# A change to a kernel

A Trainium2 kernel in raw Bass. Each change is traced through the code before it is run; then its result is given, and at the end why.

## The inputs

From the reference program:

~~~python
D_MODEL = 1024
BATCH = 1
SEQ = 128
DEPTH = 2
DEC_BATCH = 1
DEC_SEQ = 512
PAST_LEN = 128
GRID_W = 64
HEAD_DIM = 64
N_HEADS = 8
N_KV_HEADS = 2
ATTN_WIDTH = N_HEADS * HEAD_DIM
KV_WIDTH = N_KV_HEADS * HEAD_DIM
POOL_WIDTH = D_MODEL - ATTN_WIDTH
POOL_WINDOWS = (2, 4, 8, 16)
N_POOL_GROUPS = 4
POOL_GROUP_DIM = POOL_WIDTH // N_POOL_GROUPS
IN_WIDTH = ATTN_WIDTH + 2 * KV_WIDTH + POOL_WIDTH
D_FF = 2816
CONV_WIDTH = 3
Q_BLOCK = 128
ROPE_THETA = 10000.0
EPS = 1e-6
N_MOD = 6
kernel_name = 'hybrid_attn_pool_diffusion_trunk'
_drawn_inputs = setup_inputs
def setup_inputs(seed: int = 0) -> dict:
    key = jax.random.key(seed)
    ks = jax.random.split(key, 24)
    nrm = jax.random.normal
    f32 = jnp.float32
    d = D_MODEL
    return {
        'x_prompt': nrm(ks[0], (BATCH, SEQ, d), f32),
        'x_sample': nrm(ks[1], (DEC_BATCH, DEC_SEQ, d), f32),
        'cache_k': nrm(ks[2], (DEC_BATCH, DEPTH, PAST_LEN, N_KV_HEADS, HEAD_DIM), f32),
        'cache_v': nrm(ks[3], (DEC_BATCH, DEPTH, PAST_LEN, N_KV_HEADS, HEAD_DIM), f32),
        'c': nrm(ks[4], (DEC_BATCH, d), f32),
        'c_ctx': nrm(ks[5], (d,), f32),
        'w_mod': nrm(ks[6], (DEPTH, d, N_MOD * d), f32) * (0.5 * d ** -0.5),
        'b_mod': nrm(ks[7], (DEPTH, N_MOD * d), f32) * 0.01,
        'norm1_g': 1.0 + 0.05 * nrm(ks[8], (DEPTH, d), f32),
        'w_in': nrm(ks[9], (DEPTH, d, IN_WIDTH), f32) * d ** -0.5,
        'q_norm_g': 1.0 + 0.05 * nrm(ks[10], (DEPTH, HEAD_DIM), f32),
        'k_norm_g': 1.0 + 0.05 * nrm(ks[11], (DEPTH, HEAD_DIM), f32),
        'w_pool': nrm(ks[12], (DEPTH, N_POOL_GROUPS, POOL_GROUP_DIM, POOL_GROUP_DIM), f32) * POOL_GROUP_DIM ** -0.5,
        'pool_scale': 1.0 + 0.05 * nrm(ks[13], (DEPTH, POOL_WIDTH), f32),
        'w_out': nrm(ks[14], (DEPTH, d, d), f32) * d ** -0.5,
        'norm2_g': 1.0 + 0.05 * nrm(ks[15], (DEPTH, d), f32),
        'w_up': nrm(ks[16], (DEPTH, d, 2 * D_FF), f32) * d ** -0.5,
        'conv_w': nrm(ks[17], (DEPTH, CONV_WIDTH, 2 * D_FF), f32) * CONV_WIDTH ** -0.5,
        'conv_b': nrm(ks[18], (DEPTH, 2 * D_FF), f32) * 0.01,
        'w_down': nrm(ks[19], (DEPTH, D_FF, d), f32) * D_FF ** -0.5,
        'final_norm_g': 1.0 + 0.05 * nrm(ks[20], (d,), f32),
    }
def setup_inputs(seed=0):
    import zlib
    import numpy as np
    out = dict(_drawn_inputs(seed))
    spreads = {}
    factors = {'cache_k': 8.0,
     'cache_v': 6.665,
     'b_mod': 3.696,
     'q_norm_g': 8.0,
     'pool_scale': 3.926,
     'conv_b': 8.0}
    for name, (base, spread) in spreads.items():
        noise = np.random.default_rng([zlib.crc32(name.encode()), seed]).standard_normal(out[name].shape)
        drawn = base * np.exp(spread * noise) if base else spread * noise
        out[name] = __import__('jax').numpy.asarray(drawn.astype(out[name].dtype))
    for name, factor in factors.items():
        out[name] = (out[name] * factor).astype(out[name].dtype)
    return out
~~~

## The kernel

This version passes the check below. Parts that the changes do not touch are left out, as marked.

~~~python
from contextlib import ExitStack
import numpy as np
import concourse.bass as bass
from concourse import mybir
F32 = mybir.dt.float32
F32R = mybir.dt.float32r
ALU = mybir.AluOpType
ACT = mybir.ActivationFunctionType
AX_X = mybir.AxisListType.X
P = 128
HALF = P // 2
QUAD = 32
# ... lines 13 to 16 left out
PAD = max(WINDOWS) // 2
def ds(start, size):
    return bass.ds(start, size)
def shape_constants(n_prompt, n_sample, head_dim):
    ident = np.eye(P, dtype=np.float32)
# ... lines 22 to 38 left out
    return np.concatenate([
        ident, block, ones, np.cos(angle), (np.sin(angle) * sign),
        np.broadcast_to(edges.reshape(1, -1), (P, edges.size)), fold], axis=1).astype(np.float32)
def build(nc, x_prompt, x_sample, cache_k, cache_v, c, c_ctx, w_mod, b_mod, norm1_g, w_in,
          q_norm_g, k_norm_g, w_pool, pool_scale, w_out, norm2_g, w_up, conv_w, conv_b,
          w_down, final_norm_g, consts, y_prompt, y_sample, new_k, new_v):
    DEPTH, D, IN_WIDTH = w_in.shape
    TP, TS = x_prompt.shape[1], x_sample.shape[1]
    T = TP + TS
    HALF_T = T // 2
    PAST = cache_k.shape[2]
    HD = cache_k.shape[4]
    KV = cache_k.shape[3] * HD
    NPOOL = w_pool.shape[1]
    AW = D - NPOOL * P
    NH = AW // HD
    GRP = NH // cache_k.shape[3]
    FF = w_down.shape[1]
    NK = D // P
    NT = T // P
    NQ = AW // P
    NF = FF // P
    NG = 2
    FG = NF // NG
    N_MOD = 6
    SCALE = float(HD) ** -0.5
    assert TP == P and TS % P == 0 and KV == P and PAST == P and NF % NG == 0 and HALF_T % 2 == 0
    SEG = ((0, 0, TP), (1, TP, T))
# ... lines 67 to 74 stand in the diff
        return L * PER_LAYER
    def tile_out(L):
        return tile_in(L) + N_IN
    def tile_up(L, g):
        return tile_out(L) + N_OUT + g * PER_GROUP
    def tile_down(L, g):
        return tile_up(L, g) + 2 * FG
    THIRD = [t + 2 for L in range(DEPTH) for t in (tile_in(L), tile_up(L, 0))]
    BLOCKS = [1, 0] + list(range(2, NT))
    UNITS = [(b, h) for b in BLOCKS for h in range(NH)]
    NU = len(UNITS)
    with ExitStack() as ctx:
        def sb(name, shape, dt=F32, at=ctx):
            return at.enter_context(nc.sbuf_tensor(name, shape, dt))
        def sem(name):
            return ctx.enter_context(nc.semaphore(name))
# ... lines 91 to 99 left out
        ident, head_ones, ones = (cst[:, i * P:(i + 1) * P] for i in range(3))
        cos, sin = (cst[:, 3 * P + i * TS:3 * P + (i + 1) * TS] for i in range(2))
# ... lines 102 to 108 left out
        wp = sb("wp", [P, NPOOL, P])
        past = sb("past", [P, 2, P])
        val = sb("val", [P, NT, P])
        k_out = sb("k_out", [P, P])
        sq = sb("sq", [P, 2, T])
        ssum = sb("ssum", [P, T])
        v_feat = sb("v_feat", [P, T])
# ... lines 116 to 119 left out
        with ExitStack() as inputs:
            in_hi = sb("in_hi", [P, NK, T], F32R, at=inputs)
            in_lo = sb("in_lo", [P, NK, T], F32R, at=inputs)
# ... lines 123 to 130 left out
            with ExitStack() as own:
# ... lines 132 to 140 left out
                U_P, U_S = PAD, TP + 2 * PAD
# ... lines 142 to 154 left out
        pair = [ctx.enter_context(nc.psum_tensor(f"pair{i}", [P, 2 * 512], F32)) for i in range(4)]
        LIN0 = 512 - HALF_T
        lin = [pair[i][:, LIN0:LIN0 + T] for i in range(4)]
        MODP = 832
        V_BMOD, V_CONVB, V_N1, V_N2, V_PS, V_QG, V_KG = (0, 0), (0, 48), (0, 92), (0, 100), (0, 108), (0, 112), (0, 113)
        V_TAP = ((1, 0), (1, NF * 2), (2, 0))
        V_FIN = (2, 44)
        N_ROWS = (114, 88, 52)
        assert 2 * NF == 44 and NK == 8
        def v(L, place, i, n=1):
            return vec[:, L, place[0], ds(place[1] + i, n)]
# ... lines 166 to 172 left out
        s_lin, s_free = sem("lin_done"), sem("lin_free")
        s_gain, s_mfirst = sem("gain_ready"), sem("first_used")
        s_mraw = [sem(f"mod_loaded{i}") for i in range(2)]
        s_macc, s_mred, s_mod = sem("mod_accumulated"), sem("mod_reduced"), sem("mod_ready")
# ... lines 177 to 183 left out
        s_vf, s_vt, s_val, s_pkt, s_pk = sem("v_copied"), sem("v_transposed"), sem("values_ready"), sem("past_transposed"), sem("past_key_ready")
        s_kt, s_kout = sem("new_key_transposed"), sem("new_key_copied")
        s_past, s_wp = sem("past_loaded"), sem("w_pool_loaded")
        s_out = sem("outputs_written")
        s_upad, s_u, s_tree, s_tstep, s_pooled = sem("pads_cleared"), sem("u_ready"), sem("window_sums"), sem("tree_step"), sem("pooled")
        s_pm, s_phi, s_plo = sem("pool_mixed"), sem("pool_hi"), sem("pool_lo")
# ... lines 190 to 192 left out
        s_pt, s_pte, s_o, s_ohi, s_olo = sem("prob_transposed"), sem("prob_t_ready"), sem("head_done"), sem("o_hi"), sem("o_lo")
# ... lines 194 to 199 left out
        w_up_v = [w_up[L].rearrange("(k p) n -> p k n", p=P) for L in range(DEPTH)]
        w_down_v = [w_down[L].rearrange("(k p) n -> p k n", p=P) for L in range(DEPTH)]
        def unit(C, k):
            return (C - 2) * NK + k
        def mlp_chunks(L, g):
            first = L * N_MOD + 5 + 3 * g
# ... lines 206 to 211 stand in the diff
            return rq[:, sign, at:at + 1]
        def up_result(g, j, s):
            return lin[2 + s if g == 0 and isinstance(j, int) and j == 1 else s]
        def e_of(n):
            return E_TILE.index(n) if n in E_TILE else None
        def upd_out(L):
# ... lines 218 to 221 left out
        def _(sp):
# ... lines 223 to 226 left out
            def load_mod(C, k, s):
                if C is None:
# ... lines 229 to 237 left out
            def load_in(L, n):
                load_w(tile_in(L) + n, n % 2, w_in_v[L][:, :, IN_COLUMN[n]:IN_COLUMN[n] + P], NK)
            def load_out(L, m):
                load_w(tile_out(L) + m, m % 2, w_out_v[L][:, :, m * P:(m + 1) * P], NK)
            sp.dma_start(ident, consts[:, 0:P]).then_inc(s_const0, 16)
# ... lines 243 to 259 left out
            sp.dma_start(xin[:, 1:NT, :], x_sample[0].rearrange("(t p) d -> p t d", p=P)).then_inc(s_x, 16)
# ... lines 261 to 267 left out
            for L in range(DEPTH):
                if L > 0:
                    sp.wait_ge(s_o, L * NU)
                sp.dma_start(past[:, 0, :], cache_k[0, L].rearrange("t h d -> t (h d)")).then_inc(s_past, 16)
                sp.dma_start(past[:, 1, :], cache_v[0, L].rearrange("t h d -> t (h d)")).then_inc(s_past, 16)
                sp.dma_start(wp[:, :, :], w_pool[L].rearrange("g c d -> c g d")).then_inc(s_wp, 16)
# ... lines 274 to 305 left out
                for g in range(NG):
                    A, B, C = mlp_chunks(L, g)
# ... lines 308 to 338 left out
            for b in range(NT):
                sp.wait_ge(s_yn, b + 1)
                dst = y_prompt[0] if b == 0 else y_sample[0, (b - 1) * P:b * P, :]
                sp.dma_start(dst, yout[:, b, :]).then_inc(s_out, 16)
            sp.wait_ge(s_out, 16 * (NT + 2 * DEPTH))
        @block.gpsimd
        def _(pool):
# ... lines 346 to 363 left out
            for L in range(DEPTH):
                if L > 0:
                    pool.wait_ge(s_lin, tile_in(L))
# ... lines 367 to 376 left out
                for g in range(NPOOL):
                    pool.wait_ge(s_u, 2 * (L * NPOOL + g + 1))
                    src, lo, hi = u[:, g, :], 0, U_W
                    for r in range(g + 1):
# ... lines 381 to 383 left out
                        if r == 0 and L * NPOOL + g > 0:
                            pool.wait_ge(s_pooled, L * NPOOL + g)
# ... lines 386 to 392 left out
                    for s, (at, n) in enumerate(((U_P, TP), (U_S, TS))):
                        for e_, a0 in enumerate((at, at + n - PAD)):
                            pool.tensor_tensor(src[:, a0:a0 + PAD], src[:, a0:a0 + PAD], edge[:, g, s, e_, :],
                                               ALU.mult).then_inc(s_tree, 1)
                for e in range(NE):
                    E = L * NE + e
# ... lines 399 to 402 left out
                    pool.tensor_tensor(rope[:, 1, :], rope[:, 0, :], sin, ALU.mult).then_inc(s_rp, 1)
                    pool.tensor_tensor(tgt, tgt, cos, ALU.mult).then_inc(s_rp, 1)
# ... lines 405 to 409 left out
                for g in range(NG):
                    def gate(j, L=L, g=g):
# ... lines 412 to 414 left out
                        pool.tensor_tensor(silu_a[:, :], silu_a[:, :], conv[:, 1, :], ALU.mult).then_inc(s_act, 1)
# ... lines 416 to 418 left out
                        pool.tensor_tensor(act_lo[:, j, :], silu_a[:, :], act_hi[:, j, :].bitcast(F32),
                                           ALU.subtract).then_inc(s_alo, 1)
# ... lines 421 to 426 left out
        def _(act_e):
            def hi(n, s, nk):
# ... lines 429 to 431 left out
                act_e.activation(w_hi[:, s, 0:nk, :], w_raw[:, s, 0:nk, :], ACT.Copy).then_inc(s_whi, 1)
            def slot_loads(n, s):
                return n // 2 + 1 if isinstance(n, int) else (n - s) // 2 + 1
            def hi_third(n, nk, w):
                act_e.wait_ge(s_raw[0], 16 * slot_loads(n, 0))
                act_e.activation(w[:, 0:nk, :], w_raw[:, 0, 0:nk, :], ACT.Copy).then_inc(s_whi, 1)
            def hi_at(base, i, s, nk):
                act_e.wait_ge(s_raw[s], 16 * (i + (base // 2 + 1)))
                act_e.wait_ge(s_lin, 2 * i + (base + s - 1))
                act_e.activation(w_hi[:, s, 0:nk, :], w_raw[:, s, 0:nk, :], ACT.Copy).then_inc(s_whi, 1)
# ... lines 442 to 448 left out
            def std(i):
                act_e.wait_ge(s_stat, i + 1)
                act_e.activation(rtok[:, :], pair[3][:, 0:NT], ACT.Sqrt, bias=eps[:, 0:1], scale=1.0 / D).then_inc(s_sd, 1)
            def norm(i, L, which):
                std(i)
                act_e.wait_ge(s_mod, L * N_MOD + 3 * which + 1)
# ... lines 455 to 460 left out
            act_e.activation(cond[:, :, :].rearrange("p a b -> p (a b)"), pair[2][0:P, 0:2 * NK], ACT.Silu).then_inc(s_cond, 1)
# ... lines 462 to 466 left out
            for k in range(NK):
                act_e.wait_ge(s_xt, k + 1)
                act_e.activation(x[:, k, :], pair[2 + k % 2][:, 0:T], ACT.Copy).then_inc(s_xe, 1)
# ... lines 470 to 476 left out
            for L in range(DEPTH):
                norm(2 * L, L, 0)
                hi_third(tile_in(L) + 2, NK, w_third_in)
                def k_std():
                    act_e.wait_ge(s_qst, L * NE + 1)
                    act_e.activation(k_rstd[:, :], lin[3], ACT.Sqrt, bias=eps[:, 0:1], scale=1.0 / HD).then_inc(s_qsd, 1)
                def q_std():
                    act_e.wait_ge(s_qst, (L + 1) * NE)
                    act_e.activation(rq[:, 0, :], pair[3][:, 0:NQ * NT * 2], ACT.Sqrt, bias=eps[:, 1:2],
                                     scale=1.0 / (HD * SCALE ** 2)).then_inc(s_qsd, 1)
                def q_hi(e):
                    act_e.wait_ge(s_qk, L * NE + e + 1)
                    for i in range(2):
                        a = i * HALF
                        act_e.activation(q_st[a:a + HALF, 2 * (e - 1) + i, :], qk[a:a + HALF, e % 3, :],
                                         ACT.Copy).then_inc(s_qs_hi, 1)
                for n in range(N_IN):
                    N = tile_in(L) + n
                    act_e.wait_ge(s_lin, N + 1)
                    e = e_of(n)
                    if e is not None:
                        E = L * NE + e
# ... lines 499 to 502 left out
                        act_e.activation(sq[:, E % 2, :], lin[n % 2], ACT.Square).then_inc(s_qsq, 1)
                        if e == 3:
                            act_e.wait_ge(s_kn, L + 1)
                        elif e > 3:
                            act_e.wait_ge(s_qs, 2 * (L * NQ + e - 3))
                        if e == 0:
                            act_e.activation(qk[:, 0, :], lin[n % 2], ACT.Copy).then_inc(s_free, 1)
                        else:
                            act_e.activation(qk[:, e % 3, :], lin[n % 2], ACT.Copy, scale=v(L, V_QG, 0)).then_inc(s_free, 1)
                    elif n == IN_V:
# ... lines 513 to 530 stand in the diff
                            for a in (g * HALF, (1 - g) * HALF):
# ... lines 532 to 556 stand in the diff
                            act_e.wait_ge(s_pt, un - 2)
                        act_e.activation(prob[i % 3][:, 0:nkeys], lin[i % 2][:, 0:nkeys], ACT.Exp,
                                         bias=small[:, i % 3, 0:1], scale=rq_of(0, i),
                                         accum_out=small[:, i % 3, 1:2]).then_inc(s_exp, 1)
                    if 2 <= i < NU + 2:
                        j = i - 2
                        nkeys = P if UNITS[j][0] == 0 else T
                        act_e.wait_ge(s_pt, L * NU + j + 1)
# ... lines 565 to 570 stand in the diff
                        act_e.wait_ge(s_o, L * NU + (pos + 1) * NH)
                        act_e.activation(in_hi[:, 0:NQ, b * P:(b + 1) * P], o_bank(pos), ACT.Copy).then_inc(s_ohi, 1)
                up = tile_up(L, 0)
                out = tile_out(L)
                for m in range(N_OUT):
                    N = out + m
                    act_e.wait_ge(s_lin, N + 1)
# ... lines 578 to 580 left out
                act_e.preload_act_table(ACT.Silu)
                for g in range(NG):
                    def up_iter(j, nxt, nk, L=L, g=g):
                        n = (L * NG + g) * FG + j
                        base = tile_up(L, g)
                        for s in range(2):
# ... lines 587 to 592 left out
                            act_e.activation(conv[:, s, :], up_result(g, j, s), ACT.Identity, bias=v(L, V_CONVB, s * NF + g * FG + j),
                                             scale=v(L, V_TAP[1], s * NF + g * FG + j)).then_inc(s_ctr, 1)
# ... lines 595 to 612 left out
                    for m in range(NK):
# ... lines 614 to 617 left out
                        if g == NG - 1:
                            squares(2 * L + 2, upd_down(L, g) + m + 1, m)
                            if L == DEPTH - 1:
                                if m >= 2:
                                    act_e.wait_ge(s_yt, m - 1)
                                act_e.activation(yf[:, m % 2, :], x[:, m, :], ACT.Copy,
                                                 scale=v(0, V_FIN, m)).then_inc(s_y, 1)
            std(2 * DEPTH)
        @block.vector
        def _(dve):
            def y_copy(m):
                dve.wait_ge(s_yt, m + 1)
                dve.tensor_copy(yout[:, :, m * P:(m + 1) * P],
                                pair[2 + m % 2][:, 0:T].rearrange("p (t c) -> p t c", t=NT)).then_inc(s_ye, 1)
            def o_low(L, pos):
                b = BLOCKS[pos]
                dve.wait_ge(s_ohi, L * NT + pos + 1)
                dve.tensor_tensor(in_lo[:, 0:NQ, b * P:(b + 1) * P], o_bank(pos),
                                  in_hi[:, 0:NQ, b * P:(b + 1) * P].bitcast(F32), ALU.subtract).then_inc(s_olo, 1)
            def lo(n, s, nk):
                dve.wait_ge(s_whi, n + 1)
                if isinstance(n, int) and n in THIRD:
                    dve.wait_ge(s_lin, n - 1)
                    w = w_third_in if n % PER_LAYER == 2 else w_third
                    dve.tensor_tensor(w_lo[:, s, 0:nk, :], w_raw[:, s, 0:nk, :], w[:, 0:nk, :].bitcast(F32),
                                      ALU.subtract).then_inc(s_wlo, 1)
                    return
                dve.tensor_tensor(w_lo[:, s, 0:nk, :], w_raw[:, s, 0:nk, :], w_hi[:, s, 0:nk, :].bitcast(F32),
                                  ALU.subtract).then_inc(s_wlo, 1)
# ... lines 647 to 651 left out
            def mod_unit_at(C, k, s, half, first, conds=(0, 1)):
# ... lines 653 to 657 left out
                for ci in conds:
                    if first:
                        dve.tensor_scalar(mod_acc[:, ci, :], mod_raw[:, s, :], cond[:, ci, 0:1], None,
                                          ALU.mult).then_inc(s_macc, 1)
                    else:
                        dve.wait_ge(s_macc, 2 * k + (2 * unit(C, 0) + ci - 1))
                        dve.scalar_tensor_tensor(out=mod_acc[:, ci, :], in0=mod_raw[:, s, :],
                                                 scalar=cond[:, ci, ds(k, 1)], in1=mod_acc[:, ci, :],
                                                 op0=ALU.mult, op1=ALU.add).then_inc(s_macc, 1)
# ... lines 667 to 675 left out
            def mod_finish(C):
                if C is None:
                    return
                L, ch = C // N_MOD, C % N_MOD
                if C < 2:
                    dve.wait_ge(s_mfirst, NK)
                    for ci in range(2):
                        sums = pair[C][:, :].rearrange("p (j i r) -> p i j r", j=NK, i=2)[:, ci, :, 0]
                        ins = dve.tensor_tensor(mod[:, L, ch, ci, :], sums, v(L, V_BMOD, ch * NK, NK), ALU.add)
                else:
                    dve.wait_ge(s_mred, C - 1)
                    for r in range(P // QUAD):
                        rows_ = slice(r * QUAD, (r + 1) * QUAD)
                        sums = pair[2][rows_, MODP:MODP + 2 * D // QUAD].rearrange("p (i k r) -> p i k r", i=2, r=P // QUAD)
                        bias = vec[rows_, L, V_BMOD[0], V_BMOD[1] + ch * NK:V_BMOD[1] + (ch + 1) * NK]
                        ins = dve.tensor_tensor(mod[rows_, L, ch, :, :], sums[:, :, :, r],
                                                bias.rearrange("p (o k) -> p o k", o=1).to_broadcast([QUAD, 2, NK]), ALU.add)
                ins.then_inc(s_mod, 1)
                if ch % 3 == 1:
                    dve.wait_ge(s_mod, C + 1)
                    for ci in range(2):
                        ins = dve.scalar_tensor_tensor(out=gain[:, L, ch // 3, ci, :], in0=mod[:, L, ch, ci, :],
                                                       scalar=1.0, in1=v(L, (V_N1, V_N2)[ch // 3], 0, NK),
                                                       op0=ALU.add, op1=ALU.mult)
                    ins.then_inc(s_gain, 1)
            def norm(i, L, which):
# ... lines 702 to 705 left out
                for k in range(NK + 1):
                    if k < NK:
                        for ci, a, b in SEG:
                            if k >= 2:
                                dve.wait_ge(s_h, 2 * (i * NK + k - 2) + 1 + ci)
                            dve.scalar_tensor_tensor(out=norm_t[:, k % 2, a:b], in0=x[:, k, a:b],
                                                     scalar=gain[:, L, which, ci, k:k + 1], in1=lin[3][:, a:b],
                                                     op0=ALU.mult, op1=ALU.mult).then_inc(s_nt, 1)
                    if k > 0:
                        for ci, a, b in SEG:
                            dve.wait_ge(s_hhi, 2 * (i * NK + k - 1) + 1 + ci)
                            dve.scalar_tensor_tensor(out=in_lo[:, k - 1, a:b], in0=norm_t[:, (k - 1) % 2, a:b],
                                                     scalar=mod[:, L, 3 * which, ci, k - 1:k],
                                                     in1=in_hi[:, k - 1, a:b].bitcast(F32),
                                                     op0=ALU.add, op1=ALU.subtract).then_inc(s_h, 1)
# ... lines 721 to 732 left out
            for L in range(DEPTH):
                norm(2 * L, L, 0)
                def k_norm():
# ... lines 736 to 738 left out
                    dve.wait_ge(s_free, L * (N_IN - NPOOL) + 1)
                    for d, a, b in ((keys[:, 0:TP], 0, TP), (keys[:, TP + PAST:], TP, T)):
                        ins = dve.scalar_tensor_tensor(out=d, in0=qk[:, 0, a:b], scalar=v(L, V_KG, 0),
                                                       in1=k_rstd[:, a:b], op0=ALU.mult, op1=ALU.mult)
                    ins.then_inc(s_kn, 1)
                    dve.wait_ge(s_kn, L + 1)
                def q_recip():
                    dve.wait_ge(s_qsd, 2 * L + 2)
                    dve.reciprocal(rq[:, 0, :], rq[:, 0, :]).then_inc(s_qrs, 1)
                    dve.wait_ge(s_qrs, 2 * L + 2)
                    dve.tensor_scalar(rq[:, 1, :], rq[:, 0, :], -1.0, None, ALU.mult).then_inc(s_nrq, 1)
                def shuffle(e):
                    E = L * NE + e
                    if e > 0:
                        dve.wait_ge(s_free, L * (N_IN - NPOOL) + E_TILE[e] - IN_K + 1)
                    if E > 0:
                        dve.wait_ge(s_rp, 2 * E)
                    latent = keys[:, TP + PAST:] if e == 0 else qk[:, e % 3, TP:T]
                    dve.stream_shuffle(rope[:, 0, :], latent, [(i + 16) % 32 for i in range(32)]).then_inc(s_shuf, 1)
                def q_low(e):
                    for i in range(2):
                        a, o = i * HALF, (1 - i) * HALF
                        dve.wait_ge(s_qs_hi, 2 * (L * NQ + e - 1) + i + 1)
                        dve.tensor_tensor(q_st[o:o + HALF, 2 * (e - 1) + i, :], qk[a:a + HALF, e % 3, :],
                                          q_st[a:a + HALF, 2 * (e - 1) + i, :].bitcast(F32),
                                          ALU.subtract).then_inc(s_qs, 1)
                def window_end(g):
                    dve.wait_ge(s_tree, 4 * (L * NPOOL + g + 1))
                    for at, n in ((U_P, TP), (U_S, TS)):
                        ins = dve.scalar_tensor_tensor(out=u[:, g, at:at + n], in0=tree[:, g % 2, at:at + n],
# ... lines 769 to 779 stand in the diff
                    dve.wait_ge(s_lin, N + 1)
                    if n < NPOOL:
                        if n == 0:
                            dve.wait_ge(s_upad, 3 * (L + 1))
                        src = lin[2 if n == 2 else n % 2]
# ... lines 785 to 818 stand in the diff
                        nkeys = P if UNITS[i][0] == 0 else T
                        dve.wait_ge(s_s, un + 1)
                        dve.tensor_reduce(small[:, i % 3, 3:4], lin[i % 2][:, 0:nkeys], AX_X, ALU.max).then_inc(s_max, 1)
                        dve.wait_ge(s_max, un + 1)
                        if i >= 3:
                            dve.wait_ge(s_exp, un - 2)
                        if i == 0:
                            dve.wait_ge(s_nrq, L + 1)
                        dve.tensor_tensor(small[:, i % 3, 0:1], small[:, i % 3, 3:4], rq_of(1, i), ALU.mult)\
                           .then_inc(s_neg, 1)
                    if i > 0:
                        un, j = L * NU + i - 1, (i - 1) % 3
                        nkeys = P if UNITS[i - 1][0] == 0 else T
                        dve.wait_ge(s_exp, un + 1)
                        dve.reciprocal(small[:, j, 2:3], small[:, j, 1:2]).then_inc(s_rec, 1)
# ... lines 834 to 841 stand in the diff
                        k = i // 4 - 1
                        mod_unit(3, k, k % 2, (i % 4 // 2,))
                    if L == 0 and i == 4 + 4 * NK:
                        mod_part_sums(3)
                o_low(L, NT - 1)
                for m in range(N_OUT):
                    N = tile_out(L) + m
                    if m == 0:
                        dve.wait_ge(s_mod, L * N_MOD + 3)
                    residual(N, m % 2, L, 2, m)
                    lo(N + 2, m % 2, NK)
                    if L == 0 and m == 1:
                        mod_finish(3)
# ... lines 855 to 859 left out
                    if L == 0 and m == NK - 1:
                        mod_finish(4)
                norm(2 * L + 1, L, 1)
                for g in range(NG):
                    base = tile_up(L, g)
                    A, B, C = mlp_chunks(L, g)
                    def up_iter(j, nxt, nk, chunk=None, j0=0, L=L, g=g, base=base):
                        n = (L * NG + g) * FG + j
                        for s in range(2):
                            dve.wait_ge(s_ctr, 2 * n + s + 1)
                            tap = 4 * (2 * n + s)
                            for r, (t, sh) in enumerate(((0, -1), (2, 1))):
                                for ci, a, b in SEG:
# ... lines 873 to 875 left out
                                    ins = dve.scalar_tensor_tensor(
                                        out=conv[:, s, d0:d1], in0=up_result(g, j, s)[:, d0 + sh:d1 + sh],
                                        scalar=v(L, V_TAP[t], s * NF + g * FG + j), in1=conv[:, s, d0:d1],
                                        op0=ALU.mult, op1=ALU.add).then_inc(s_tap, 1)
# ... lines 880 to 899 left out
                    dve.wait_ge(s_mod, (L + 1) * N_MOD)
# ... lines 901 to 918 left out
            for b in range(NT):
                dve.tensor_scalar(yout[:, b, :], yout[:, b, :], rtok[:, b:b + 1], None, ALU.mult).then_inc(s_yn, 1)
        @block.tensor
        def _(pe):
# ... lines 923 to 930 left out
            def linear(n, s, nk, rhs_hi, rhs_lo, dst=None, wait_k=None, order=None):
                pe.wait_ge(s_wlo, n + 1)
                order = list(order or range(nk))
                for k in order:
                    if wait_k is not None:
                        wait_k(k)
                    ins = split_matmul(lin[s] if dst is None else dst, s, k, rhs_hi, rhs_lo, k, k == order[0], k == order[-1])
                ins.then_inc(s_lin, 1)
# ... lines 939 to 964 left out
            def stat(i, between=None):
                pe.wait_ge(s_ss, (i + 1) * (NK - 1))
                if i % 2 == 1:
                    pe.wait_ge(s_olo, (i // 2 + 1) * NT)
# ... lines 969 to 986 left out
            def mod_reduce(C):
                if C is None:
                    return
                pe.wait_ge(s_mpart, C - 1)
                pe.wait_ge(s_mod, C)
                pe.matmul(pair[2][:, MODP:MODP + 2 * D // QUAD], fold, mod_part[:, :, :].rearrange("p i b -> p (i b)"),
                          start=True, stop=True).then_inc(s_mred, 1)
            def keep_busy(n):
                for _ in range(n):
                    pe.matmul(pair[2][:, 0:P], ident, ones, start=True, stop=True)
# ... lines 997 to 1022 left out
            pe.transpose(pair[2][:, 0:2 * NK], cond_rows[:, :], ident[0:2 * NK, 0:2 * NK]).then_inc(s_vec_t, 1)
# ... lines 1024 to 1050 left out
            def q_stat(E):
                pe.wait_ge(s_qsq, E + 1)
                if E % NE == 0:
                    for hf in range(2):
                        a = hf * HALF_T
                        ins = pe.matmul(lin[3][:, a:a + HALF_T], head_ones, sq[:, E % 2, a:a + HALF_T], start=True, stop=True)
                else:
                    if E % NE == 1:
                        pe.wait_ge(s_qsd, 2 * (E // NE) + 1)
                    for b in range(NT):
                        c = ((E % NE - 1) * NT + b) * 2
                        ins = pe.matmul(pair[3][:, c:c + 2], sq[:, E % 2, b * P:(b + 1) * P], head_ones[:, 0:P:HD],
                                        start=True, stop=True)
                ins.then_inc(s_qst, 1)
            for L in range(DEPTH):
                if L == 0:
                    pe.wait_ge(s_mod, 2)
                else:
                    pe.wait_ge(s_xupd, upd_down(L - 1, NG - 1) + NK)
                linear_pair(tile_in(L), NK, in_hi, in_lo, *h_wait(2 * L))
                linear_third(tile_in(L) + 2, NK, in_hi, in_lo, lin[2], w_third_in)
                for n in range(3, N_IN):
                    if n - 2 < IN_K:
# ... lines 1074 to 1116 stand in the diff
                    pe.wait_ge(s_qs, 2 * L * NQ + h + 1)
                    runs = ((0, 0, 2 * P),) if b == 0 else tuple((TP + hf * HALF_T, hf * HALF_T, HALF_T) for hf in range(2))
                    for kc, oc, n in runs:
                        for r, kk in enumerate((k_hi, k_lo)):
                            ins = pe.matmul(lin[i % 2][:, oc:oc + n], q_st[:, h, b * P:(b + 1) * P],
                                            kk[:, h // GRP, kc:kc + n], start=r == 0, stop=r == 1)
                    ins.then_inc(s_s, 1)
                def transpose_prob(i):
                    un = L * NU + i
# ... lines 1126 to 1128 left out
                    else:
                        pe.wait_ge(s_val, L + 1)
                        pe.wait_ge(s_kout, L + 1)
                    for kt in range(1 if UNITS[i][0] == 0 else NT):
                        ins = pe.transpose(pair[2][:, kt * P:(kt + 1) * P], prob[i % 3][:, kt * P:(kt + 1) * P], ident)
                    ins.then_inc(s_pt, 1)
                def weigh_pair(i):
                    b, h = UNITS[i]
                    pos = i // NH
                    un = L * NU + i
                    g = h // GRP
                    pe.wait_ge(s_pte, un + 2)
                    if h == 0:
                        if pos >= 2:
# ... lines 1143 to 1148 stand in the diff
                        vv = val[:, 0, g * HD:(g + 1) * HD] if b == 0 else \
                            past[:, 1, g * HD:(g + 1) * HD] if kt == 0 else val[:, kt, g * HD:(g + 1) * HD]
                        for side in range(2):
                            ins = pe.matmul(pair[3][side * HALF:(side + 1) * HALF, c:c + P], vv,
                                            prob_place[(i + side) % 4][:, kt * P:(kt + 1) * P],
                                            start=kt == 0, stop=kt == nkt - 1)
                            if kt == nkt - 1:
# ... lines 1156 to 1161 stand in the diff
                    if i + 2 < NU:
# ... lines 1163 to 1168 stand in the diff
                    if k == 0:
                        pe.wait_ge(s_olo, (L + 1) * NT)
                for m in range(N_OUT):
                    if m == 2 and L == 0:
                        mod_reduce(3)
                    if m >= 2:
                        pe.wait_ge(s_xupd, upd_out(L) + m - 1)
                    linear(tile_out(L) + m, m % 2, NK, in_hi, in_lo, wait_k=out_wait if m == 0 else None,
                           order=list(range(NQ, NK)) + list(range(NQ)))
                norm_stat(2 * L + 1, 4 if L == 0 else None)
                for g in range(NG):
                    base = tile_up(L, g)
                    A, B, C = mlp_chunks(L, g)
                    def up_iter(j, L=L, g=g, base=base):
                        for s in range(2):
                            pe.wait_ge(s_tap, 8 * j + (8 * (L * NG + g) * FG - 4 + 4 * s))
                            linear(2 * j + (base + s), s, NK, in_hi, in_lo)
                    if g == 0:
                        pe.wait_ge(s_xupd, upd_out(L) + NK)
                        linear_pair(base, NK, in_hi, in_lo, *h_wait(2 * L + 1))
                        pe.wait_ge(s_mod, L * N_MOD + 5)
                        linear_third(base + 2, NK, in_hi, in_lo, lin[2], w_third)
                        linear(base + 3, 1, NK, in_hi, in_lo, lin[3])
                    else:
                        for s in range(2):
                            pe.wait_ge(s_xupd, upd_down(L, g - 1) + NK - 1 + s)
                            linear(base + s, s, NK, in_hi, in_lo)
# ... lines 1196 to 1249 left out
~~~

## The check

Each version is built for the chip and then run in the instruction-level simulator with its race detector on. The run must end, and the outputs must be finite and agree with the reference within bounds. A version can fail by a data race, a semaphore race, a deadlock, NaN or inf, wrong values, a read of memory that it has not written, or a refusal by the build. The simulator fills memory that was never written with NaN and refuses most reads of bytes that still belong to an earlier tile. The race detector takes semaphore waits and drains, with what follows from them, as order. Queue order serves between TensorE's matmuls and transposes, except in the row-tile case below; on another engine it does not order a compute instruction's write after an earlier compute instruction's read, whatever the distance. It also counts as data races, when nothing orders them, two engines on one PSUM bank and 32-partition quadrant, reads included; two matmuls from different row tiles of one tiling mode into one bank and quadrant; and two Pool instructions in which different Q7 cores both read or both write the same 16 partitions, the cores being counted from each operand's start partition. A wait on an engine's compute instruction covers its earlier compute instructions. Most reads of SBUF or PSUM bytes last written under another tensor's name are refused, padding included.

## Change 1, to the kernel above

~~~diff
--- before.py
+++ after.py
@@ -67,8 +67,8 @@
     N_IN, N_OUT = IN_WIDTH // P, NK
     PER_GROUP = 2 * FG + NK
     PER_LAYER = N_IN + N_OUT + NG * PER_GROUP
-    IN_U, IN_K, IN_V, IN_Q = 0, NPOOL, NPOOL + 1, NPOOL + 2
-    IN_COLUMN = [AW + 2 * KV + P * g for g in range(NPOOL)] + [AW, AW + KV] + [P * t for t in range(NQ)]
+    IN_U, IN_K, IN_Q, IN_V = 0, NPOOL, NPOOL + 1, NPOOL + 1 + NQ
+    IN_COLUMN = [AW + 2 * KV + P * g for g in range(NPOOL)] + [AW] + [P * t for t in range(NQ)] + [AW + KV]
     NE = 1 + NQ
     E_TILE = [IN_K] + [IN_Q + t for t in range(NQ)]
     def tile_in(L):
@@ -206,6 +206,8 @@
             return [C if C < DEPTH * N_MOD else None for C in range(first, first + 3)]
         def o_bank(pos):
             return pair[3][:, (pos % 2) * 512:(pos % 2) * 512 + NQ * P].rearrange("p (t c) -> p t c", t=NQ)
+        NMIX = NPOOL + 1
+        mix = pair[3][:, 512:1024]
         def rq_of(sign, i):
             b, h = UNITS[i]
             at = (h // 2 * NT + b) * 2 + h % 2
@@ -513,18 +515,12 @@
                         act_e.activation(v_feat[:, :], lin[n % 2], ACT.Copy).then_inc(s_free, 1)
                     if N + 2 not in THIRD:
                         hi(N + 2, n % 2, NK)
-                    if n == IN_K + 1:
+                    if n == IN_K:
                         k_std()
                     if n == IN_Q + 1:
-                        act_e.wait_ge(s_vt, L + 1)
-                        if L > 0:
-                            act_e.wait_ge(s_out, 16 * 2 * L)
-                            act_e.wait_ge(s_o, L * NU)
-                        act_e.activation(val[:, :, :], pair[2][:, 0:T].rearrange("p (t c) -> p t c", t=NT),
-                                         ACT.Copy).then_inc(s_val, 1)
+                        act_e.wait_ge(s_pkt, L + 1)
                         act_e.activation(keys[:, TP:TP + PAST], pair[2][:, T:T + P], ACT.Copy).then_inc(s_pk, 1)
-                        act_e.wait_ge(s_val, L + 1)
-                        act_e.dma_start(new_v[0, L].rearrange("t h d -> t (h d)"), val[:, 0, :]).then_inc(s_out, 16)
+                    if n == IN_Q + 2:
                         act_e.wait_ge(s_qk, L * NE + 1)
                         act_e.wait_ge(s_pk, L + 1)
                         for g in range(KV // HD):
@@ -532,25 +528,40 @@
                                 act_e.activation(k_hi[a:a + HALF, g, :], keys[g * HALF:(g + 1) * HALF, :],
                                                  ACT.Copy).then_inc(s_ks_hi, 1)
                     if n == IN_Q + 2:
-                        act_e.wait_ge(s_kt, L + 1)
-                        act_e.activation(k_out[:, :], pair[2][:, T:T + P], ACT.Copy).then_inc(s_kout, 1)
-                        act_e.wait_ge(s_kout, L + 1)
-                        act_e.dma_start(new_k[0, L].rearrange("t h d -> t (h d)"), k_out[:, :]).then_inc(s_out, 16)
                         q_hi(1)
                     if n == IN_Q + 3:
+                        act_e.wait_ge(s_kt, L + 1)
+                        if L > 0:
+                            act_e.wait_ge(s_out, 16 * 2 * L)
+                        act_e.activation(k_out[:, :], pair[2][:, T:T + P], ACT.Copy).then_inc(s_kout, 1)
                         q_hi(2)
-                for g in range(NPOOL):
-                    act_e.wait_ge(s_pm, L * NPOOL + g + 1)
-                    act_e.activation(in_hi[:, NQ + g, :], lin[g % 2], ACT.Copy,
-                                     scale=v(L, V_PS, g)).then_inc(s_phi, 1)
-                    if g == 1:
                         q_std()
-                q_hi(3)
+                        act_e.preload_act_table(ACT.Exp)
+                def mix_hi(j):
+                    act_e.wait_ge(s_pm, L * NMIX + j + 1)
+                    if j < NPOOL:
+                        act_e.activation(in_hi[:, NQ + j, TP:T], mix, ACT.Copy, scale=v(L, V_PS, j)).then_inc(s_phi, 1)
+                        return
+                    for g in range(NPOOL):
+                        ins = act_e.activation(in_hi[:, NQ + g, 0:TP], mix[:, g * P:(g + 1) * P], ACT.Copy, scale=v(L, V_PS, g))
+                    ins.then_inc(s_phi, 1)
+                def values():
+                    act_e.wait_ge(s_vt, L + 1)
+                    if L > 0:
+                        act_e.wait_ge(s_out, 16 * 2 * L)
+                        act_e.wait_ge(s_o, L * NU)
+                    act_e.activation(val[:, :, :], pair[2][:, 0:T].rearrange("p (t c) -> p t c", t=NT),
+                                     ACT.Copy).then_inc(s_val, 1)
+                def new_cache_out():
+                    act_e.wait_ge(s_val, L + 1)
+                    act_e.dma_start(new_v[0, L].rearrange("t h d -> t (h d)"), val[:, 0, :]).then_inc(s_out, 16)
+                    act_e.wait_ge(s_kout, L + 1)
+                    act_e.dma_start(new_k[0, L].rearrange("t h d -> t (h d)"), k_out[:, :]).then_inc(s_out, 16)
                 for i in range(NU + 4):
                     if i < NU:
                         un = L * NU + i
                         nkeys = P if UNITS[i][0] == 0 else T
-                        if i == 2:
+                        if i == 3:
                             q_hi(NQ)
                         act_e.wait_ge(s_neg, un + 1)
                         if i >= 3:
@@ -565,6 +576,13 @@
                         if j >= 4:
                             act_e.wait_ge(s_o, L * NU + j - 3)
                         act_e.activation(prob_place[j % 4][:, 0:nkeys], pair[2][:, 0:nkeys], ACT.Copy).then_inc(s_pte, 1)
+                    if i == 0:
+                        q_hi(3)
+                        values()
+                    if i % 2 == 0 and i // 2 < NMIX:
+                        mix_hi(i // 2)
+                    if i == 2 * NMIX:
+                        new_cache_out()
                     if i >= 4 and (i - 3) % NH == 0:
                         pos = (i - 3) // NH - 1
                         b = BLOCKS[pos]
@@ -769,11 +787,18 @@
                                                        scalar=1.0 / WINDOWS[g], in1=u[:, g, at:at + n],
                                                        op0=ALU.mult, op1=ALU.subtract)
                     ins.then_inc(s_pooled, 1)
-                def pool_low(g):
-                    dve.wait_ge(s_phi, L * NPOOL + g + 1)
-                    dve.scalar_tensor_tensor(out=in_lo[:, NQ + g, :], in0=lin[g % 2], scalar=v(L, V_PS, g),
-                                             in1=in_hi[:, NQ + g, :].bitcast(F32), op0=ALU.mult,
-                                             op1=ALU.subtract).then_inc(s_plo, 1)
+                def mix_low(j):
+                    dve.wait_ge(s_phi, L * NMIX + j + 1)
+                    if j < NPOOL:
+                        dve.scalar_tensor_tensor(out=in_lo[:, NQ + j, TP:T], in0=mix, scalar=v(L, V_PS, j),
+                                                 in1=in_hi[:, NQ + j, TP:T].bitcast(F32), op0=ALU.mult,
+                                                 op1=ALU.subtract).then_inc(s_plo, 1)
+                        return
+                    for g in range(NPOOL):
+                        ins = dve.scalar_tensor_tensor(out=in_lo[:, NQ + g, 0:TP], in0=mix[:, g * P:(g + 1) * P],
+                                                       scalar=v(L, V_PS, g), in1=in_hi[:, NQ + g, 0:TP].bitcast(F32),
+                                                       op0=ALU.mult, op1=ALU.subtract)
+                    ins.then_inc(s_plo, 1)
                 units_at = {0: (0, 1), 1: (2, 3), 2: (4,), 3: (5,), 4: (6,), 5: (7,)} if L == 0 else {}
                 for n in range(N_IN):
                     N = tile_in(L) + n
@@ -785,34 +810,31 @@
                         dve.tensor_copy(u[:, n, U_P:U_P + TP], src[:, 0:TP]).then_inc(s_u, 1)
                         dve.tensor_copy(u[:, n, U_S:U_S + TS], src[:, TP:T]).then_inc(s_u, 1)
                     lo(N + 2, n % 2, NK)
-                    if e_of(n - 1) is not None:
+                    if e_of(n - 1) is not None and n < IN_V:
                         if e_of(n - 1) == 0:
                             k_norm()
                         shuffle(e_of(n - 1))
                     if 2 <= n < 2 + NPOOL:
                         window_end(n - 2)
-                    if n == IN_Q + 1:
+                    if n == IN_Q + 2:
                         for g in range(KV // HD):
                             for i, a in enumerate((g * HALF, (1 - g) * HALF)):
                                 dve.wait_ge(s_ks_hi, (L * 2 + g) * 2 + 1)
                                 own = slice(g * HALF, (g + 1) * HALF)
                                 dve.tensor_tensor(k_lo[a:a + HALF, g, :], keys[own, :], k_hi[own, g, :].bitcast(F32),
                                                   ALU.subtract).then_inc(s_ks, 1)
-                    if n in (IN_Q + 2, IN_Q + 3):
-                        q_low(n - IN_Q - 1)
+                    if n == IN_Q + 2:
+                        q_low(1)
+                    if n == IN_Q + 3:
+                        q_low(2)
+                        shuffle(NQ)
+                        q_recip()
+                        if L == 0:
+                            mod_finish(2)
                     for k in units_at.get(n, ()):
                         mod_unit(2, k, k % 2)
                     if L == 0 and n == 5:
                         mod_part_sums(2)
-                for g in range(NPOOL):
-                    pool_low(g)
-                    if g == 0:
-                        shuffle(NQ)
-                    if g == 1:
-                        q_recip()
-                q_low(3)
-                if L == 0:
-                    mod_finish(2)
                 for i in range(NU + 1):
                     if i < NU:
                         un = L * NU + i
@@ -834,8 +856,12 @@
                         dve.wait_ge(s_rec, un + 1)
                         dve.tensor_scalar(prob[j][:, 0:nkeys], prob[j][:, 0:nkeys],
                                           small[:, j, 2:3], None, ALU.mult).then_inc(s_prob, 1)
-                    if i == 2:
+                    if i == 1:
+                        q_low(3)
+                    if i == 3:
                         q_low(NQ)
+                    if i % 2 == 1 and i // 2 < NMIX:
+                        mix_low(i // 2)
                     if 5 <= i and (i - 4) % NH == 0:
                         o_low(L, (i - 4) // NH - 1)
                     if L == 0 and i % 2 == 0 and 4 <= i < 4 + 4 * NK:
@@ -1074,43 +1100,45 @@
                         pe.wait_ge(s_u, 2 * (L * NPOOL + n - 1))
                     else:
                         pe.wait_ge(s_free, L * (N_IN - NPOOL) + n - 1 - IN_K)
-                    linear(tile_in(L) + n, n % 2, NK, in_hi, in_lo)
-                    if n > 0 and e_of(n - 1) is not None:
-                        q_stat(L * NE + e_of(n - 1))
+                    def stat_between(k, n=n):
+                        if k == NK // 2 and e_of(n - 1) is not None:
+                            q_stat(L * NE + e_of(n - 1))
+                    linear(tile_in(L) + n, n % 2, NK, in_hi, in_lo, wait_k=stat_between)
                     if n == IN_Q:
-                        pe.wait_ge(s_free, L * (N_IN - NPOOL) + IN_V - IN_K + 1)
                         pe.wait_ge(s_past, 32 * (L + 1))
-                        for b in range(NT):
-                            pe.transpose(pair[2][:, b * P:(b + 1) * P], v_feat[:, b * P:(b + 1) * P], ident)
-                        pe.transpose(pair[2][:, T:T + P], past[:, 0, :], ident).then_inc(s_vt, 1)
+                        pe.transpose(pair[2][:, T:T + P], past[:, 0, :], ident).then_inc(s_pkt, 1)
                     if n == IN_Q + 2:
                         pe.wait_ge(s_pk, L + 1)
                         pe.wait_ge(s_kn, L + 1)
                         pe.transpose(pair[2][:, T:T + P], keys[:, 0:P], ident).then_inc(s_kt, 1)
-                pe.wait_ge(s_wp, 16 * (L + 1))
-                pe.wait_ge(s_val, L + 1)
-                keep_busy(15)
-                for g in range(NPOOL):
-                    pe.wait_ge(s_pooled, L * NPOOL + g + 1)
-                    if g < 2:
-                        pe.wait_ge(s_free, L * (N_IN - NPOOL) + N_IN - 1 + g - IN_K)
+                        if L == 0:
+                            pe.wait_ge(s_kout, L + 1)
+                            mod_reduce(2)
+                def mix_product(j):
+                    if j == 0:
+                        pe.wait_ge(s_wp, 16 * (L + 1))
+                        pe.wait_ge(s_pooled, (L + 1) * NPOOL)
                     else:
-                        pe.wait_ge(s_plo, L * NPOOL + g - 1)
-                    d = lin[g % 2]
-                    pe.matmul(d[:, 0:TP], wp[:, g, :], u[:, g, U_P:U_P + TP], start=True, stop=True)
-                    cut = HALF_T - TP
-                    pe.matmul(d[:, TP:HALF_T], wp[:, g, :], u[:, g, U_S:U_S + cut], start=True, stop=True)
-                    pe.matmul(d[:, HALF_T:T], wp[:, g, :], u[:, g, U_S + cut:U_S + TS], start=True,
-                              stop=True).then_inc(s_pm, 1)
-                    if g == 1:
-                        q_stat(L * NE + NQ)
-                if L == 0:
-                    mod_reduce(2)
+                        pe.wait_ge(s_plo, L * NMIX + j)
+                    if j < NPOOL:
+                        pe.matmul(mix, wp[:, j, :], u[:, j, U_S:U_S + TS], start=True, stop=True).then_inc(s_pm, 1)
+                        return
+                    for g in range(NPOOL):
+                        ins = pe.matmul(mix[:, g * P:(g + 1) * P], wp[:, g, :], u[:, g, U_P:U_P + TP], start=True, stop=True)
+                    ins.then_inc(s_pm, 1)
+                def transpose_values():
+                    pe.wait_ge(s_free, L * (N_IN - NPOOL) + IN_V - IN_K + 1)
+                    pe.wait_ge(s_kout, L + 1)
+                    if L == 0:
+                        pe.wait_ge(s_mod, 3)
+                    for b in range(NT):
+                        ins = pe.transpose(pair[2][:, b * P:(b + 1) * P], v_feat[:, b * P:(b + 1) * P], ident)
+                    ins.then_inc(s_vt, 1)
                 def scores(i):
                     b, h = UNITS[i]
                     un = L * NU + i
                     if i < 2:
-                        pe.wait_ge(s_plo, L * NPOOL + NPOOL - 1 + i)
+                        pe.wait_ge(s_free, L * (N_IN - NPOOL) + N_IN - 1 + i - IN_K)
                         pe.wait_ge(s_ks, 4 * (L + 1))
                     else:
                         pe.wait_ge(s_exp, un - 1)
@@ -1143,6 +1171,8 @@
                             pe.wait_ge(s_olo, L * NT + pos - 1)
                         if pos == 0:
                             pe.wait_ge(s_qsd, 2 * (L + 1))
+                        if pos == 1:
+                            pe.wait_ge(s_plo, (L + 1) * NMIX)
                     c = (pos % 2) * 512 + h // 2 * P
                     nkt = 1 if b == 0 else NT
                     for kt in range(nkt):
@@ -1156,6 +1186,8 @@
                                 ins.then_inc(s_o, 1)
                 scores(0)
                 scores(1)
+                transpose_values()
+                mix_product(0)
                 for i in range(NU + 3):
                     if i >= 4 and i % 2 == 0:
                         weigh_pair(i - 4)
@@ -1163,6 +1195,8 @@
                         scores(i + 2)
                     if 1 <= i <= NU:
                         transpose_prob(i - 1)
+                    if i % 2 == 1 and (i + 1) // 2 < NMIX:
+                        mix_product((i + 1) // 2)
                 for i in range(2):
                     pe.wait_ge(s_exp, (L + 1) * NU - 1 + i)
                 def out_wait(k):
~~~

### Trace

1. The hunks, in order.
 - Tile order: IN_Q and IN_V swap, and IN_COLUMN follows.
 - NMIX and `mix = pair[3][:, 512:1024]` are new.
 - ACT input loop: k_std, the past-key copy, k_hi, k_out, q_hi and q_std move, touching s_pkt, s_pk, s_kt, s_kout, s_qst.
 - ACT: the pooling block leaves, and mix_hi, values and new_cache_out enter the unit loop (pair[3] bank 1, pair[2], s_pm, s_phi, s_val, s_out).
 - DVE: pool_low becomes mix_low, and q_low, shuffle(NQ), q_recip and mod_finish(2) move.
 - PE: q_stat moves inside linear, the past transpose signals s_pkt, mod_reduce(2) moves into the input loop, and mix_product and transpose_values are new.
 - PE scores waits on s_free, and weigh_pair and the unit loop gain waits and calls.

2. Constants. D=1024, NPOOL=4, AW=512, NQ=4, IN_WIDTH=1280, so N_IN=10. T=640, NT=5, NU=40, NE=5. IN_U=0, IN_K=4, IN_Q=5, IN_V=9. E_TILE=[4,5,6,7,8]. IN_COLUMN is four pool columns (768 to 1152), then 512 for K, then 0, 128, 256, 384 for Q, then 640 for V: ten entries that match the weight layout. `N_IN - NPOOL` is 6, the s_free increments per layer, one for each of tiles 4 to 9.

3. q_stat inside linear. `if k == NK // 2 and e_of(n - 1) is not None: q_stat(...)`. n=3 and n=4 call nothing. n=5 calls q_stat(0), and n=9 calls q_stat(4). Does its start flag spoil the open group? q_stat(0) writes lin[3] (pair[3], columns 192 to 832) while linear(5) writes lin[1] in pair[1]. The Trainium skill says a first_mm clears only the bank it targets, so the group in lin[1] survives. Harmless.

4. Can k_std at ACT n=4 block PE? ACT at n=4 has done Square (s_qsq) and the qk copy (s_free), then hi(6), then waits s_qst 1. q_stat(0) sits in linear(5), which needs w_lo(5). DVE makes that at n=3 from ACT's hi(5), also at n=3. q_stat needs s_qsq 1, already given. In linear(6), q_stat(1) waits s_qsd 1, which k_std gives. This closes.

5. Past key. After linear(5), PE transposes `past[:, 0, :]` into pair[2] columns 640 to 768 and increments s_pkt, a semaphore the earlier code already declares. lin[2] there last held tile 2, and linear(5) was preceded by `pe.wait_ge(s_u, 2 * (L * NPOOL + n - 1))`, which is 8 at L=0, so DVE's copies of tiles 0 to 3 are complete. ACT at n=6 waits s_pkt 1, copies to keys and increments s_pk. No conflict.

6. k_hi at ACT n=7 waits s_qk 1 and s_pk 1. s_qk follows Pool's rope of e=0, fed by shuffle(0) at DVE n=5 after k_norm, which uses s_qsd 1 and s_free 1. DVE at n=7 waits s_ks_hi and then s_qs_hi, both from ACT at n=7. All of these precede any need for tile 8.

7. The new PE block at n = IN_Q + 2 = 7, just after linear(7):
 `pe.transpose(pair[2][:, T:T + P], keys[:, 0:P], ident).then_inc(s_kt, 1)`
 `if L == 0:` / `pe.wait_ge(s_kout, L + 1)` / `mod_reduce(2)`.
 Question: who increments s_kout, and when? The printed increment is ACT's `act_e.activation(k_out[:, :], pair[2][:, T:T + P], ACT.Copy).then_inc(s_kout, 1)`. The diff takes it out of `if n == IN_Q + 2` and puts it under `if n == IN_Q + 3`, beside q_hi(2), so ACT issues it at n=8.

8. What precedes ACT's n=8 body: `N = tile_in(L) + n` then `act_e.wait_ge(s_lin, N + 1)`. At L=0 that is s_lin >= 9. The increments are one per tile, in `linear`: `ins.then_inc(s_lin, 1)`. When PE reaches the wait of step 7, tiles 0 to 7 are done and s_lin is 8. The ninth increment comes from linear(8), which stands in PE's next trip, after the wait on s_kout. So PE holds at s_kout >= 1 (value 0), and ACT holds at s_lin >= 9 (value 8).

9. Could anything else break the cycle? The bodies of linear_pair and linear_third are left out, but ACT's own waits of N+1 and `pool.wait_ge(s_lin, tile_in(L))` fix s_lin as a count of finished tiles. stat_between adds none, and mod_reduce increments s_mred only. The old code met the s_kout copy at ACT tile IN_Q+2, which needed only that same tile's linear; the delay to the next tile is what closes the loop. PE runs in program order, and ACT is strict FIFO per the Trainium skill's TensorE page, which allows only an LDWEIGHTS pull-ahead on PE. No MATMUL of linear(8) passes the wait. The cycle needs no particular timing and appears in layer 0.

10. DVE and Pool in the meantime: DVE at n=8 calls lo(10), then q_low(2), which waits on ACT's s_qs_hi of n=8. It stalls too. The weight loads run ahead only as far as their slots free.

11. Remaining places, briefly. mix is bank 1 of pair[3]. PE's mix_product(j+1) waits s_plo for DVE's read of j, ACT's mix_hi waits s_pm, and mix_low waits s_phi, so the three engines take turns. pos 0 of weigh_pair writes bank 0, and pos 1 first waits `s_plo` 5 at L=0. mix_product(4) issues at PE i=7, mix_hi(4) at ACT i=8 and mix_low(4) at DVE i=9; weigh_pair(8) issues at PE i=12, after them. q_std reads pair[3] columns 0 to 40 before pos 0 writes, through s_qsd 2. new_cache_out adds two s_out increments of 16 per layer, as before, and the final total 16*(NT+4) stands. None of this is reached.

12. Do earlier moved accesses race before the stall? Up to tile 7 the touched ones include the past transpose (s_u, s_past, s_pkt), the keys copy (s_pk), lin[3] under k_std (s_qst, s_qsd) and the keys transpose (s_pk, s_kn). Each of these has a wait between writer and reader.

13. Weighing. The cross-wait of steps 7 and 8 is met on every schedule, in the first layer's input projections, before attention or any output. No printed access before it is unordered. The forecast is that the run stops with PE waiting for the new-key copy and ACT waiting for tile 8.

Verdict before the run: it deadlocks (chance of passing: 3 in 100).

### Result

The version deadlocked.

~~~text
DeadlockException: Deadlock detected!
simulate(): machine quiescent with 8 timeline(s) still parked — deadlock:
  Core 0: PE waits for ACT, ACT waits for PE.
  The program has branches, so an instruction said to be still to come may never run.
  Core 0: PE is stuck at I-6586 (EventSemaphore, just before kernel.py:1018): new_key_copied (Sem150) is 0 and must be >= 1. ACT I-1339 (Activation, kernel.py:536) would add 1, but comes 5 instructions after I-1331, where ACT is stuck; 1 more instruction would add to it.
  Core 0: ACT is stuck at I-1331 (EventSemaphore, just before kernel.py:505): lin_done (Sem114) is 8 and must be >= 9. PE I-6643 (Matmult, kernel.py:954) would add 1, but comes 55 instructions after I-6586, where PE is stuck; 99 more instructions would add to it.
  Core 0: DVE is stuck at I-2987 (EventSemaphore, just before kernel.py:663): lin_done (Sem114) is 8 and must be >= 9. PE I-6643 (Matmult, kernel.py:954) would add 1, but comes 55 instructions after I-6586, where PE is stuck; 99 more instructions would add to it.
  Core 0: PL is stuck at I-884 (TensorTensor, kernel.py:405): qk_shuffled (Sem141) is 3 and must be >= 4. DVE I-2991 (StreamShuffle, kernel.py:775) would add 1, but comes 3 instructions after I-2987, where DVE is stuck; 6 more instructions would add to it.
  Core 0: SP is stuck at I-126 (DMACopy, kernel.py:228): w_lo_ready (Sem113) is 10 and must be >= 11. DVE I-2988 (TensorTensor, kernel.py:663) would add 1, but comes 1 instruction after I-2987, where DVE is stuck; 1
~~~

## Trying a fix

Steps 7 and 8 found this: PE I-6586 waits for new_key_copied 1 at 0, and ACT I-1331 for lin_done 9 at 8. The repair must keep bank 1 ordered, so PE's wait and `mod_reduce(2)` move behind the ninth linear, leaving ACT's deferred copy alone.

~~~diff
--- before.py
+++ after.py
@@ -1112,7 +1112,7 @@
                         pe.wait_ge(s_kn, L + 1)
                         pe.transpose(pair[2][:, T:T + P], keys[:, 0:P], ident).then_inc(s_kt, 1)
-                        if L == 0:
-                            pe.wait_ge(s_kout, L + 1)
-                            mod_reduce(2)
+                    if n == IN_Q + 3 and L == 0:
+                        pe.wait_ge(s_kout, L + 1)
+                        mod_reduce(2)
                 def mix_product(j):
                     if j == 0:
~~~

After linear(8), s_lin is 9, so ACT reaches the k_out copy before `q_std()`. PE then reduces and runs linear(9), whose q_stat(4) releases q_std. DVE's `mod_finish(2)` comes after `q_recip()`, so s_mred arrives in time, and transpose_values still waits for s_mod 3. The remaining risk is a fault in the attention loop, never yet reached; the printed turns on mix appear to close, so a pass is likelier than not. Chance of passing: 85 in 100.

The patched version passed the check.

The run passes, so the cycle is gone and no second fault showed under the checker; the patched version was not run on a chip. The patch cures the fault. `mod_reduce(2)` stays in the input loop, one tile later, so PE still waits for `s_kout` ahead of tile 9. By the code, issuing ACT's `k_out` copy at the end of tile 7 would also break the cycle; no run tested that.

## Why change 1 failed

A wait can be met only if the work that leads to its increment does not itself stand behind that wait in program order. Before the change, `mod_reduce(2)` stood after the input loop and the pooling block. Its order after the `k_out` read came from PE's waits on `s_free` and `s_plo` there: ACT and DVE raise these behind that read, and the input loop had no PE wait on `s_kout`.

A chip would hang too: the code's order on two queues decides it, and the Trainium skill's page on debugging hangs lists an unsatisfiable set of semaphore waits as a cause (not run on a chip).

The trace in hindsight. The forecast was right. Steps 7 and 8 decided it.

Step 9 is misleading in "the delay to the next tile is what closes the loop". ACT's copy stood at tile 8 before (IN_Q=6, `IN_Q + 2`) and stands at tile 8 now (IN_Q=5, `IN_Q + 3`). It is one tile later only against the key transpose, which moved to tile 7. What closes the loop is that the new PE wait on `s_kout` stands at tile 7, one tile ahead of that copy.

Step 10 is false in "DVE at n=8 calls lo(10), then q_low(2)": DVE stops earlier, at the trip's opening `dve.wait_ge(s_lin, N + 1)`.

Step 6's use of s_qsd in k_norm rests on left-out lines. The pass of the patched version bears out step 11's pooling order under the checker.

To carry over. When a wait is added to a trip of one engine's loop, or moved into an earlier trip, find the trip in which the other engine issues the increment, and check that no wait ahead of that increment needs work the first engine issues only behind its own wait.
